# A change to a kernel

A Trainium2 kernel in Tile. Each change is traced through the code before it is run; then its result is given, and at the end why.

## The inputs

From the reference program:

~~~python
D_MODEL = 1024
BATCH = 1
SEQ = 1024
DEPTH = 1
DEC_BATCH = 8
DEC_SEQ = 1
PAST_LEN = 8192
PAGE_SIZE = 128
S5_WIDTH = D_MODEL // 2
S5_GROUP = 16
S5_GROUPS = S5_WIDTH // S5_GROUP
S5_STATE = 64
DT_MIN = 1e-3
DT_MAX = 1e-1
RWKV_HEAD = 64
RWKV_WIDTH = D_MODEL // 2
RWKV_HEADS = RWKV_WIDTH // RWKV_HEAD
W_LORA = 64
A_LORA = 64
G_LORA = 128
N_SHIFT = 3 * RWKV_WIDTH + W_LORA + A_LORA + G_LORA
RWKV_SPLITS = (RWKV_WIDTH, 2 * RWKV_WIDTH, 3 * RWKV_WIDTH, 3 * RWKV_WIDTH + W_LORA, 3 * RWKV_WIDTH + W_LORA + A_LORA)
N_IN = S5_WIDTH + N_SHIFT + 2 * D_MODEL
D_FF = 128 * ((8 * D_MODEL // 3 + 127) // 128)
N_MOD = 9
NORM_EPS = 1e-6
GN_EPS = 64e-5
kernel_name = 'hybrid_s5_rwkv7_macaron_adaln_step'
_first_inputs = setup_inputs
_narrow_inputs = setup_inputs
~~~

The reference program's inputs, by name, type and shape:

~~~text
x_prompt: float32 [1, 1024, 1024]
x_sample: float32 [8, 1, 1024]
c_prompt: float32 [1, 1024]
c_sample: float32 [8, 1024]
state_s5_re: float32 [8, 32, 64]
state_s5_im: float32 [8, 32, 64]
state_wkv: float32 [8, 8, 64, 64]
state_shift: float32 [8, 1792]
w_ada: float32 [1024, 9216]
b_ada: float32 [9216]
g_ffn1: float32 [1024]
g_mix: float32 [1024]
g_ffn2: float32 [1024]
g_final: float32 [1024]
ffn1_w1: float32 [1024, 2816]
ffn1_w3: float32 [1024, 2816]
ffn1_w2: float32 [2816, 1024]
ffn2_w1: float32 [1024, 2816]
ffn2_w3: float32 [1024, 2816]
ffn2_w2: float32 [2816, 1024]
w_in: float32 [1024, 4352]
mu_shift: float32 [1792]
s5_lam_re: float32 [32, 64]
s5_lam_im: float32 [32, 64]
s5_log_dt: float32 [32]
s5_b_re: float32 [32, 64, 16]
s5_b_im: float32 [32, 64, 16]
s5_c_re: float32 [32, 16, 64]
s5_c_im: float32 [32, 16, 64]
s5_d: float32 [512]
s5_glu_v: float32 [512, 1024]
s5_glu_g: float32 [512, 1024]
rwkv_w0: float32 [512]
rwkv_w2: float32 [64, 512]
rwkv_a0: float32 [512]
rwkv_a2: float32 [64, 512]
rwkv_g2: float32 [128, 512]
rwkv_k_k: float32 [512]
rwkv_k_a: float32 [512]
rwkv_r_k: float32 [8, 64]
rwkv_ln_w: float32 [512]
rwkv_ln_b: float32 [512]
rwkv_proj: float32 [512, 1024]
w_out: float32 [1024, 1024]
~~~

## The kernel

This version passes the check below. Parts that the changes do not touch are left out, as marked.

~~~python
import math
from contextlib import ExitStack
from itertools import chain, cycle
import numpy as np
import concourse.bacc as bacc
import concourse.bass as bass
import concourse.tile as tile
from concourse import mybir
from concourse.bass_utils import run_bass_kernel_spmd
F32 = mybir.dt.float32
F32R = mybir.dt.float32r
I32 = mybir.dt.int32
U32 = mybir.dt.uint32
AF = mybir.ActivationFunctionType
ALU = mybir.AluOpType
AX = mybir.AxisListType
PSUM = bass.MemoryType.PSUM
DRAM = bass.MemoryType.DRAM
P = 128
D = 1024
KD = D // P
NP = 1024
NB = 8
T = NP + NB
CH = T // 3
LP = NP - 2 * CH
FF = 2816
NF = FF // P
NORM_EPS = 1e-6
GN_EPS = 64e-5
HS = (slice(0, 64), slice(64, 128))
CF = (("ident", P), ("ones", P), ("bones", P), ("su", 64), ("ui", 64), ("up", P), ("i64", 64))
CF_W = sum(w for _, w in CF)
# ... lines 34 to 50 left out
def cs(c):
    return slice(c * CH, (c + 1) * CH)
class Net:
    def __init__(self, tc, ins, outs, ctx):
        self.tc = tc
        self.nc = tc.nc
        self.i = ins
        self.o = outs
        self.io = {**ins, **outs}
        self.ctx = ctx
        self.n = 0
        self.gates = {}
        self.a = {}
    def nm(self, s):
        self.n += 1
        return f"{s}_{self.n}"
    def pool(self, ctx, name, bufs=1, space=None, side=None):
        kw = dict(name=name, bufs=bufs)
        if space is not None:
            kw["space"] = space
        if space is not DRAM:
            kw["reuse_waits"] = "tile"
        if side is not None:
            kw["side"] = side
        return ctx.enter_context(self.tc.tile_pool(**kw))
    def t(self, pool, shape, tag, dt=F32, bufs=None):
        kw = {} if bufs is None else {"bufs": bufs}
        return pool.tile(list(shape), dt, name=self.nm(tag), tag=tag, **kw)
# ... lines 79 to 97 left out
    def split(self, hi, lo, src):
        nc = self.nc
        nc.scalar.copy(hi, src)
        nc.vector.tensor_sub(lo, src, hi.bitcast(F32))
    def wload(self, *srcs, pool=None):
        nc = self.nc
        wp, nw, rp, nr = pool or (self.wp if isinstance(self.wp, tuple) else next(self.wp))
        shape = [P] + list(srcs[0].shape[1:])
        n = shape[1]
        if len(srcs) > 1:
            shape[1] *= len(srcs)
        raw = self.t(rp or self.wp[0], shape, "wr", bufs=nr)
        hi = self.t(wp, shape, "wh", F32R, bufs=nw)
        lo = self.t(wp, shape, "wl", F32R, bufs=nw)
        for q, src in enumerate(srcs):
            nc.sync.dma_start(raw if len(srcs) == 1 else raw[:, q * n:(q + 1) * n], src)
        self.split(hi, lo, raw)
        return hi, lo
    def wcols(self, w, j, n=P, pool=None):
        return self.wload(w[:, j * n:(j + 1) * n].rearrange("(k p) f -> p k f", p=P), pool=pool)
    def dense(self, terms, c, cols=None, pt=None, ends=(True, True)):
        nc = self.nc
        cols = cs(c) if cols is None else cols
        n = cols.stop - cols.start
        pt = self.t(self.pp, [P, n], next(self.banks)) if pt is None else pt
        last = len(terms) - 1 if ends[1] else -1
        for q, (wh, wl, xh, xl) in enumerate(terms):
            nc.tensor.matmul(pt, wh, xh[:, cols], start=q == 0 and ends[0], stop=False)
            nc.tensor.matmul(pt, wh, xl[:, cols], start=False, stop=False)
            nc.tensor.matmul(pt, wl, xh[:, cols], start=False, stop=q == last)
        return pt
    def dense_first(self, ws, xh, xl, c, mid=None):
        nc = self.nc
        pts = [self.t(self.pp, [P, CH], next(self.banks)) for _ in ws]
        cols, last = cs(c), KD - 1
        for k in range(KD):
            if mid is not None and k == KD // 2:
                mid()
            for pt, (wh, wl) in zip(pts, ws):
                nc.tensor.matmul(pt, wh[:, k], xh[k][:, cols], start=k == 0, stop=False)
                nc.tensor.matmul(pt, wh[:, k], xl[k][:, cols], start=False, stop=False)
                nc.tensor.matmul(pt, wl[:, k], xh[k][:, cols], start=False, stop=k == last)
        return pts
    def tr(self, out, in_):
        k = in_.shape[0]
        self.nc.tensor.transpose(out, in_, self.ident[:k, :k])
    def ada_init(self, sp):
        nc, cp = self.nc, self.cp
        c9 = self.t(sp, [P, D], "xin", bufs=3)[0:9]
        nc.scalar.dma_start(c9[0:1, :], self.i["c_prompt"])
        nc.scalar.dma_start(c9[1:9, :], self.i["c_sample"])
        nc.scalar.activation(c9, c9, AF.Silu)
        ba = self.t(sp, [72, P], "ba")
        nc.scalar.dma_start(ba, self.i["b_ada"].rearrange("(m p) -> m p", p=P))
        gn = self.t(sp, [32, P], "gn")
        for q, g in enumerate(("g_ffn1", "g_mix", "g_ffn2", "g_final")):
            nc.scalar.dma_start(gn[8 * q:8 * q + 8, :], self.i[g].rearrange("(m p) -> m p", p=P))
        cT = self.t(cp, [P, KD, 32], "cT")
        nc.vector.memset(cT, 0.0)
        pt = self.t(self.pp, [P, KD, 9], "mm")
        for k in range(KD):
            self.tr(pt[:, k, :], c9[:, k * P:(k + 1) * P])
        nc.vector.tensor_copy(cT[:, :, 0:9], pt)
        self.cT = cT
        pt = self.t(self.pp, [P, 104], "mm")
        self.tr(pt[:, 0:72], ba)
        self.tr(pt[:, 72:104], gn)
        vb = self.t(cp, [P, 104], "vb")
        nc.vector.tensor_copy(vb, pt)
        self.bada = vb[:, 0:72]
        self.gn = vb[:, 72:104]
        self.mod = self.t(cp, [P, 72, 9], "mod")
    def ada_steps(self, strips, pool):
        nc = self.nc
        w = self.i["w_ada"]
        ng = len(strips)
        pt = self.t(self.pp, [P, 512], "ada")
        for k in range(KD):
            for g, c0 in enumerate(strips):
                wt = self.t(pool, [P, 512], "wada")
                nc.sync.dma_start(wt, w[k * P:(k + 1) * P, c0:c0 + 512])
                nc.tensor.matmul(pt[32 * g:32 * g + 32, :], self.cT[:, k, :], wt, start=k == 0, stop=k == KD - 1)
            if k < KD - 1:
                yield
        m = 32 * ng
        row = self.t(pool, [P, 512], "adarow", bufs=1)
        nc.vector.tensor_copy(row[:m], pt[:m])
        pq = self.t(self.pp, [P, 4, P], "ada")
        for q in range(4):
            self.tr(pq[:, q, :m], row[:m, q * P:(q + 1) * P])
        for g, c0 in enumerate(strips):
            m0 = c0 // P
            nc.vector.tensor_add(
                self.mod[:, m0:m0 + 4, :], pq[:, :, 32 * g:32 * g + 9],
                self.bada[:, m0:m0 + 4].unsqueeze(2).to_broadcast([P, 4, 9]))
        yield
    def norm_params(self, q, ks):
        nc = self.nc
        a = self.a[q]
        n = ks.stop - ks.start
        sc = self.mod[:, 24 * q + 8 + ks.start:24 * q + 8 + ks.stop, :]
        nc.vector.scalar_tensor_tensor(
            a[:, ks, :], sc, 1.0, self.gn[:, 8 * q + ks.start:8 * q + ks.stop].unsqueeze(2).to_broadcast([P, n, 9]),
            op0=ALU.add, op1=ALU.mult)
    def gate_params(self, q, mul):
        nc = self.nc
        if q not in self.gates:
            g = self.gates[q] = self.t(self.cp, [P, 8, 9], f"modG{q}")
            nc.vector.tensor_scalar(g, self.mod[:, 24 * q + 16:24 * q + 24, :], mul, None, op0=ALU.mult)
        return self.gates[q]
    def rsqrt(self, pt, scale, eps_col, pool, floor=None, n=CH, m=P, tmp=None, nv=1):
        nc = self.nc
        sfx = "" if n == CH else str(n)
        v = self.t(pool, [P, n], "rs_v" + sfx, bufs=3 if n == 1 else nv)[:m]
        y, a = (self.t(pool, [P, n], tmp or tag + sfx, bufs=1 if tmp is None and n > 1 else 3)[:m] for tag in ("rs_y", "rs_a"))
        if floor is None:
            e = self.eps[:m, eps_col:eps_col + 1]
            nc.vector.tensor_scalar(v, pt, scale, e, op0=ALU.mult, op1=ALU.add)
        else:
            nc.vector.tensor_scalar(v, pt, floor, None, op0=ALU.max)
        self.root(v, y, a)
        return v
    def root(self, v, y, a):
        nc = self.nc
        nc.scalar.activation(y, v, AF.Abs_reciprocal_sqrt)
        nc.vector.tensor_mul(a, y, y)
        nc.vector.scalar_tensor_tensor(a, a, -0.5, v, op0=ALU.mult, op1=ALU.mult)
        nc.vector.scalar_tensor_tensor(v, a, 1.5, y, op0=ALU.add, op1=ALU.mult)
    def square_chunk(self, h, c, pool):
        nc = self.nc
        acc = [None, None]
        for k in range(KD):
            sq = self.t(pool, [P, CH], "ss_sq" if k > 1 else f"ss_{k}", bufs=3 if k > 1 else 1)
            nc.scalar.activation(sq, h[k][:, cs(c)], AF.Square)
            if k < 2:
                acc[k] = sq
            else:
                nc.vector.tensor_add(acc[k % 2], acc[k % 2], sq)
        return acc
    def rstd_chunk(self, acc, pool, tag="mm", nv=1):
        nc = self.nc
        pt = self.t(self.pp, [P, CH], tag)
        for z in range(2):
            nc.tensor.matmul(pt, self.ones, acc[z], start=z == 0, stop=z == 1)
        return self.rsqrt(pt, 1.0 / D, 0, pool, tmp="ss_sq", nv=nv)
    def norm_apply(self, h, q, c, rs, xh, xl, pool, nt):
        nc, v = self.nc, self.nc.vector
        sh, a = self.mod[:, 24 * q:24 * q + 8, :], self.a[q]
        n = LP if c == 2 else CH
        ts = {}
        if c == 2:
            smp = self.t(pool, [P, KD, NB], "nm_s", bufs=1)
            for k in range(KD):
                nc.gpsimd.tensor_mul(smp[:, k], h[k][:, NP:], rs[:, n:])
            nc.gpsimd.tensor_mul(smp, smp, a[:, :, 1:9])
            nc.gpsimd.tensor_add(smp, smp, sh[:, :, 1:9])
        for k in range(KD + 1):
            if k < KD:
                t = ts[k] = self.t(pool, [P, CH], "nm_t", bufs=nt)
                x = h[k][:, cs(c)]
                v.scalar_tensor_tensor(t[:, :n], x[:, :n], a[:, k, 0:1], rs[:, :n], op0=ALU.mult, op1=ALU.mult)
                nc.scalar.activation(xh[k][:, cs(c)][:, :n], t[:, :n], AF.Identity, bias=sh[:, k, 0:1])
            if k:
                k, t = k - 1, ts.pop(k - 1)
                hi, lo = xh[k][:, cs(c)], xl[k][:, cs(c)]
                v.scalar_tensor_tensor(lo[:, :n], t[:, :n], sh[:, k, 0:1], hi[:, :n].bitcast(F32),
                                       op0=ALU.add, op1=ALU.subtract)
                if c == 2:
                    self.split(hi[:, n:], lo[:, n:], smp[:, k])
    def norm_steps(self, h, q, pool, params=True, nt=2, nv=1):
        self.a[q] = self.t(self.cp, [P, 8, 9], f"modA{q}")
        if params:
            self.norm_params(q, slice(0, 8))
        rs, sq = {}, {}
        def square(c):
            sq[c] = self.square_chunk(h, c, pool)
        def scale(c, tag):
            rs[c] = self.rstd_chunk(sq.pop(c), pool, tag, nv)
        return square, scale, lambda c, xh, xl: self.norm_apply(h, q, c, rs.pop(c), xh, xl, pool, nt)
    def resid(self, h, hin, pt, g, d, c):
        nc = self.nc
        np_ = LP if c == 2 else CH
        c0 = c * CH
        nc.vector.scalar_tensor_tensor(
            h[d][:, c0:c0 + np_], pt[:, :np_], g[:, d, 0:1], hin[d][:, c0:c0 + np_],
            op0=ALU.mult, op1=ALU.add)
        if c == 2:
            tm = self.t(self.cp, [P, NB], "resid_s", bufs=4)
            nc.vector.tensor_mul(tm, pt[:, LP:], g[:, d, 1:9])
            nc.vector.tensor_add(h[d][:, NP:], tm, hin[d][:, NP:])
    def ffn(self, h, q, w1, w3, w2, xh, xl, gp, groups, hooks=None, wp2=None, wide=None, wp1=None, ng=3):
        nc = self.nc
        def hidden(a1, a3, gh, gl, c, pts=None):
            p1, p3 = pts or [
                self.dense([(a[0][:, k], a[1][:, k], xh[k], xl[k]) for k in range(KD)], c) for a in (a1, a3)]
            s = self.t(gp, [P, CH], "silu", bufs=2)
            nc.scalar.activation(s, p1, AF.Silu)
            nc.vector.tensor_mul(s, s, p3)
            self.split(gh[:, cs(c)], gl[:, cs(c)], s)
            if hooks is not None:
                next(hooks, None)
        def out(b, gt, c, mid=None):
            g = self.gate_params(q, 0.5)
            for d in range(KD):
                if d == KD // 2 and mid is not None:
                    mid()
                ds_ = slice(d * P, (d + 1) * P)
                p2 = self.dense([(b[e][0][:, ds_], b[e][1][:, ds_], *gt[e]) for e in range(len(gt))], c)
                self.resid(h, h, p2, g, d, c)
        tiles = lambda: [self.t(gp, [P, T], tg, F32R, bufs=ng) for tg in ("gh", "gl")]
        load2 = lambda fs: [self.wload(w2[f * P:(f + 1) * P, :], pool=wp2) for f in fs]
        for fs in groups:
            aw, gt, b = {}, {}, None
            for step in wide or ("H.0", "H.1", "O0", "O1", "O2"):
                mid = None
                if isinstance(step, tuple):
                    step, mid = step
                if callable(step):
                    step()
                elif step[0] == "O":
                    b = b or load2(fs)
                    out(b, [gt[e] for e in range(len(fs))], int(step[1]), mid)
                else:
                    cc, e = step[1:].split(".")
                    if e == "+":
                        for e in (0, 1):
                            if e not in aw:
                                aw[e] = self.wcols(w1, fs[e]), self.wcols(w3, fs[e])
                                gt[e] = tiles()
                        pts = self.dense_first([*aw[0], *aw[1]], xh, xl, int(cc), mid)
                        for e in (0, 1):
                            hidden(*aw[e], *gt[e], int(cc), pts[2 * e:2 * e + 2])
                        continue
                    for e in (range(len(fs)) if e == "*" else (int(e),)):
                        if e not in aw:
                            aw[e] = self.wcols(w1, fs[e]), self.wcols(w3, fs[e], pool=wp1 if e else None)
                            gt[e] = tiles()
                        for c in (range(3) if cc == "" else (int(cc),)):
                            hidden(*aw[e], *gt[e], c)
    def load_x(self, h, g, pool):
        nc = self.nc
        xt = []
        n = 3 if g < 2 else 2
        for j in range(n):
            x = self.t(pool, [P, D], "xin", bufs=3)
            r0 = (3 * g + j) * P
            nc.sync.dma_start(x, self.i["x_prompt"][0, r0:r0 + P, :])
            xt.append(x)
        m = n * P
        if g == 2:
            xs = self.t(pool, [NB, D], "xin", bufs=3)
            nc.sync.dma_start(xs, self.i["x_sample"].rearrange("b s d -> (b s) d"))
            xt.append(xs)
            m += NB
        for k in range(KD):
            pt = self.t(self.pp, [P, 3 * P], "mm")
            for j, x in enumerate(xt):
                self.tr(pt[:, j * P:j * P + x.shape[0]], x[:, k * P:(k + 1) * P])
            dst = h[k][:, 3 * g * P:3 * g * P + m]
            if k % 2:
                nc.vector.tensor_copy(dst, pt[:, :m])
            else:
                nc.scalar.copy(dst, pt[:, :m])
    def final_out(self, h, c, pool, gf):
        nc, v = self.nc, self.nc.vector
        for t0 in range(c * CH, (c + 1) * CH, P):
            n = min(P, (c + 1) * CH - t0)
            m = min(n, NP - t0)
            ss = self.t(pool, [P, 2], "f_ss", bufs=3)[:n]
            pts = []
            for half in range(2):
                pt = self.t(self.pp, [P, 4, P], "mm")[:n]
                for j in range(4):
                    self.tr(pt[:, j, :], h[half * 4 + j][:, t0:t0 + n])
                pts.append(pt.rearrange("p j t -> p (j t)"))
                sq = self.t(pool, [P, 512], "f_sq", bufs=1)[:n]
                nc.scalar.activation(sq, pts[-1], AF.Square, accum_out=ss[:, half:half + 1])
            v.tensor_add(ss[:, 0:1], ss[:, 0:1], ss[:, 1:2])
            rs = self.rsqrt(ss[:, 0:1], 1.0 / D, 0, pool, n=1, m=n)
            for half in range(2):
                fs = slice(512 * half, 512 * half + 512)
                y = self.t(pool, [P, 512], "yout", bufs=4)[:n]
                if half:
                    nc.scalar.activation(y, pts[half], AF.Copy, scale=rs)
                    nc.gpsimd.tensor_mul(y, y, gf[:n, fs])
                else:
                    v.scalar_tensor_tensor(y, pts[half], rs, gf[:n, fs], op0=ALU.mult, op1=ALU.mult)
                nc.sync.dma_start(self.o["y_prompt"][0, t0:t0 + m, fs], y[:m])
                if m < n:
                    nc.sync.dma_start(self.o["y_sample"].rearrange("b s d -> (b s) d")[:, fs], y[m:])
    def exp_small(self, out, x, pool, n):
        nc = self.nc
# ... lines 390 to 428 left out
    def cmul(self, ore, oim, are, aim, bre, bim, t1, eng=None):
        e = eng or self.nc.vector
        e.tensor_mul(ore, are, bre)
        e.tensor_mul(t1, aim, bim)
        e.tensor_sub(ore, ore, t1)
        e.tensor_mul(oim, are, bim)
        e.tensor_mul(t1, aim, bre)
        e.tensor_add(oim, oim, t1)
    def s5_prep(self, sp):
# ... lines 438 to 503 left out
        bsrc = self.t(sp, [P, 2, 16, 16], "bsrc")
        for z, nm in enumerate(("s5_b_re", "s5_b_im")):
            nc.sync.dma_start(bsrc[:, z], i[nm].rearrange("(gp g2) n c -> (g2 n) gp c", g2=2))
        bb = self.t(sp, [P, 2, 16, 16], "bb")
        tb = self.t(sp, [P, 16, 16], "tb")
        bc = lambda a: a.unsqueeze(2).to_broadcast([P, 16, 16])
        self.cmul(bb[:, 0], bb[:, 1], bc(kre), bc(kim), bsrc[:, 0], bsrc[:, 1], tb)
        cT = self.t(sp, [P, 2, 16, 16], "cTs")
        for z, nm in enumerate(("s5_c_re", "s5_c_im")):
            src = i[nm].rearrange("g c n -> (g c) n")
            for qd in range(4):
                craw = self.t(sp, [P, 64], "craw", bufs=2)
# ... lines 516 to 524 left out
        for g in range(16):
# ... lines 526 to 545 left out
            for g2 in range(2):
                pk = self.t(self.pp, [16, P], "ada")
                rows = slice(64 * g2, 64 * g2 + 64)
                for z in range(2):
                    nc.tensor.matmul(pk, bb[rows, z, g, :],
# ... lines 551 to 565 left out
    def s5_quarter(self, qd, X, Xs, us, Z, h0, zs, dbc, pool, tag):
        nc, v = self.nc, self.nc.vector
        gs = slice(4 * qd, 4 * qd + 4)
        bp = self.t(pool, [P, 4, 2, P], "q_bp")
        co = self.t(pool, [P, 4, 2, 9, 16], "q_co")
# ... lines 571 to 589 left out
        S = self.t(pool, [P, 4, 2, 144], "q_S")
        for gp in range(4):
# ... lines 592 to 597 left out
        R = self.t(pool, [P, 4, 2, P], "q_R")
# ... lines 599 to 607 left out
        for gp in range(4):
# ... lines 609 to 611 left out
        H = self.t(pool, [P, 4, 2, P + 1], "q_H")
# ... lines 613 to 633 left out
        py = [self.t(self.pp, [P, 4, P], tag) for _ in range(2)]
        rows = (slice(0, 64), slice(64, 128))
        mm = lambda *a, **kw: nc.tensor.matmul(*a, skip_group_check=True, **kw)
        for g2 in range(2):
            for gp in range(4):
                g = 2 * gp + g2
                mm(py[g2][:, gp, :], uT[:, g, 0:P], mi[:, g, :], start=gp == 0, stop=False)
        for gp in range(4):
            for z in range(2):
                for g2 in range(2):
                    r = rows[g2]
                    mm(py[g2][:, gp, :], H[r, gp, z, 0:P], co[r, gp, z, 1:9, :].rearrange("p t c -> p (t c)"),
                       start=False, stop=z == 1)
        for g2 in range(2):
# ... lines 648 to 654 left out
        for g2 in range(2):
            for gp in range(4):
                g = 2 * gp + g2
                mm(pz[g2][:, gp, :], uT[:, g, 128:136], mi[:, g, 0:16], start=gp == 0, stop=False)
        for gp in range(4):
            for z in range(2):
                for g2 in range(2):
                    r = rows[g2]
                    mm(pz[g2][:, gp, :], h0q[r, z, gp, :], co[r, gp, z, 1, :], start=False, stop=z == 1)
        for g2 in range(2):
            v.tensor_mul(zq[:, g2], xsq[:, g2], dq[0:NB, g2])
# ... lines 666 to 668 left out
    def s5_mix(self, X, usT, zout, pool, tag="mm"):
# ... lines 670 to 674 left out
        h0 = self.t(pool, [P, 2, NB, 16], "s5_h0", bufs=1)
        for z, nm in enumerate(("state_s5_re", "state_s5_im")):
            hr = self.t(pool, [P, P], "s5_hr", bufs=1)
            nc.scalar.dma_start(hr, i[nm].rearrange("b (gp g2) n -> (b gp) (g2 n)", g2=2))
            pt = self.t(self.pp, [P, P], tag)
            self.tr(pt, hr)
# ... lines 681 to 696 left out
        Z = self.t(pool, [P, 8, 512], "s5_Z", bufs=1)
        for qd in range(4):
            self.s5_quarter(qd, X, Xs, us, Z, h0, zs, dbc, pool, tag)
        for ct in range(4):
            z = self.t(pool, [P, T], "s5_z", bufs=1)
            for hf in range(2):
                pt = self.t(self.pp, [P, 4, P], tag)
                for q in range(4):
                    self.tr(pt[:, q, :], Z[:, hf * 4 + q, ct * P:(ct + 1) * P])
                nc.scalar.copy(z[:, 0:NP].rearrange("p (q t) -> p t q", t=8)[:, hf * 4:hf * 4 + 4, :], pt)
            pt = self.t(self.pp, [P, NB], tag)
            self.tr(pt, zs[:, ct * P:(ct + 1) * P])
# ... lines 709 to 719 left out
    def rw_init(self, rows, keep, tag):
        nc, v, i = self.nc, self.nc.vector, self.i
        for q, nm in enumerate(("rwkv_w0", "rwkv_a0", "rwkv_k_k", "rwkv_k_a", "rwkv_ln_w", "rwkv_ln_b")):
            nc.sync.dma_start(rows[4 * q:4 * q + 4, :], i[nm].rearrange("(p c) -> p c", c=P))
        nc.sync.dma_start(rows[24:28, :], i["rwkv_r_k"].rearrange("(p h) c -> p (h c)", h=2))
        pt = self.t(self.pp, [P, 28], tag)
# ... lines 726 to 729 left out
        self.rv = {n: vec[:, 4 * q:4 * q + 4] for q, n in
                   enumerate(("w0", "a0", "kk", "ka", "lnw", "lnb", "rk", "ka1"))}
        wa2 = self.t(keep, [P, T], "rw_wa2")[:, 0:1024].rearrange("p (z f) -> p z f", z=2)
        nc.gpsimd.memset(wa2, 0.0)
# ... lines 734 to 738 left out
    def rw_clear(self, pool):
        nc = self.nc
        zero = self.t(pool, [64, 4, 64], "kf", bufs=2)
        nc.gpsimd.memset(zero, 0.0)
        for tri in self.sInv:
            for x in tri[1:]:
                for h in range(2):
                    nc.sync.dma_start(self.inv_half(x, h), zero)
    def rw_lora(self, wad, gd):
        nc = self.nc
        nc.scalar.activation(wad[0:64, :], wad[0:64, :], AF.Tanh)
        nc.scalar.activation(gd, gd, AF.Sigmoid)
        self.wad, self.sgd = wad, gd
    @staticmethod
    def inv_half(x, h):
        return x.rearrange("(j h r) -> j h r", j=4, h=2)[:, h, 0:4096].rearrange("j (p c) -> p j c", c=64)
    @staticmethod
    def inv_diag(x):
        return x.rearrange("(q r) -> q r", r=1040)[:, 0:1024].rearrange("q (t s) -> q t s", s=64)[:, :, 0:16]
    def rw_decay(self, sw, tmp, r, exps):
        nc, v = self.nc, self.nc.vector
        one = self.ones[:, 0:1]
        nc.scalar.activation(sw, sw, AF.Tanh, scale=0.5 * math.exp(-0.5))
        nc.scalar.activation(r, sw, AF.Square)
        nc.scalar.activation(tmp, r, AF.Square)
# ... lines 764 to 773 left out
    def rw_part(n):
        pp, qd = divmod(n, 8)
        return slice(128 * qd, 128 * qd + 128), [(2 * pp + a, slice(128 * a, 128 * a + 128)) for a in range(2)]
# ... lines 777 to 796 left out
        def scan(dst):
            def f(e, r):
                v.memset(dst[:, :, 0:1], 0.0)
                v.tensor_mul(dst[:, :, 1:65], c3(e), c3(r))
                fl = dst.rearrange("p c t -> p (c t)")
                v.tensor_tensor_scan(fl, fl, self.first, 0.0, op0=ALU.mult, op1=ALU.add)
            return f
# ... lines 804 to 819 left out
    def rw_solve(self, n, q, pool):
        nc, v, gp = self.nc, self.nc.vector, self.nc.gpsimd
# ... lines 822 to 828 left out
        R = self.t(pool, [P, 4, 2, 64], "R", bufs=1)
        W = self.t(pool, [P, 4, 2, 2, 64], "W", bufs=4)
# ... lines 831 to 897 left out
    def rw_quad(self, n, sv, pool):
# ... lines 899 to 914 left out
        WS = self.t(pool, [P, 4, P], "WS", bufs=2)
# ... lines 916 to 919 left out
        SUV = self.t(pool, [P, 4, 2, 2, 64], "SUV", bufs=2)
# ... lines 921 to 926 left out
        X, Y = sv["X"], sv["Y"]
        i64 = self.k["i64"].unsqueeze(1).to_broadcast([P, 4, 64])
        def prod(l, r, to=HS):
            pt = self.t(self.pp, [P, 4, 64], "qd")
            for j in range(4):
                for hs, t in zip(HS, to):
                    nc.tensor.matmul(pt[t, j], l[hs, j], r[hs, j], start=True, stop=True)
            return pt
# ... lines 935 to 941 left out
        Y = Y2
        return dict(W=sv["W"], WS=WS, rs=sv["rs"], Y=Y, SUV=SUV, dT=sv["dT"], bon=bon)
    def rw_chain(self, m, nxt, pool):
        nc, v = self.nc, self.nc.vector
        py = self.t(self.pp, [P, 2, 4, 64], "y")
        pc = self.t(self.pp, [P, 4, 2, 64], "ch")
        mm = nc.tensor.matmul
        SUV, W, WS, Y, rs = (m[x] for x in ("SUV", "W", "WS", "Y", "rs"))
        hh = list(zip(range(2), HS, HS[::-1]))
        for c in range(2):
# ... lines 952 to 972 left out
            for a, j in js:
                for h, hs, op in hh:
                    mm(py[hs, 0, j], W[:, j, 1, h], SUV[:, j, h, 1], start=c == 0 and a == 0, stop=False,
                       skip_group_check=True)
            for a, j in js:
                for h, hs, op in hh:
                    mm(py[hs, 0, j], rs[hs, j], SUV[hs, j, h, 0], start=False, stop=True, skip_group_check=True)
        return py
    def rw_tail(self, n, py, bon, pool):
        nc, v = self.nc, self.nc.vector
        tok, pairs = self.rw_part(n)
        s1 = self.t(pool, [P, 4], "t_s1")
        bc = lambda x: x.unsqueeze(2).to_broadcast([P, 4, 64])
        v.reduce_sum(s1, py[:, 0], axis=AX.X)
        v.tensor_scalar(s1, s1, 1.0 / 64, None, op0=ALU.mult)
        y = self.t(pool, [P, 4, 64], "t_y")
        v.tensor_sub(y, py[:, 0], bc(s1))
        sq = self.t(pool, [P, 4, 64], "t_o", bufs=1)
        nc.scalar.activation(sq, y, AF.Square)
# ... lines 992 to 1002 left out
        for p, ts in pairs:
            nc.scalar.activation(o[:, ts], pt[:, ts], AF.Identity, scale=self.rv["lnw"][:, p:p + 1],
                                 bias=self.rv["lnb"][:, p:p + 1])
        v.tensor_add(o, o, bon)
# ... lines 1007 to 1011 left out
    def rw_run(self, pool):
        nc, v = self.nc, self.nc.vector
        q, sv, mq = {}, {}, {}
        def quad(n):
            mq[n] = self.rw_quad(n, sv.pop(n), pool)
            if n % 8 == 0:
                for h, hs in enumerate(HS):
                    for a in range(2):
                        v.memset(mq[n]["SUV"][hs, 2 * a, h, 0], 0.0)
# ... lines 1021 to 1023 left out
        for s in range(-6, 16):
# ... lines 1025 to 1048 left out
            if s >= 0:
                for _ in tail:
                    pass
            if n < 16:
                q[n] = next(prep)
# ... lines 1054 to 1069 left out
    def rw_sample_vectors(self, pool):
        nc, v = self.nc, self.nc.vector
        smp = slice(NP, T)
        sm = self.sm = self.t(pool, [P, 12, NB, 4], "sm")
        mx = self.t(pool, [P, 3, 4, NB], "smm")
# ... lines 1075 to 1084 left out
        for p in range(4):
            pc = slice(p * P, (p + 1) * P)
            for z in range(2):
                nc.tensor.matmul(pt[:, z, p], self.wa2[:, z, pc], self.wad[:, smp], start=True, stop=True)
        perm = lambda x: x.rearrange("p a b -> p b a")
        v.tensor_add(sw, perm(pt[:, 0]), bc("w0"))
        v.tensor_add(b, perm(pt[:, 1]), bc("a0"))
        nc.scalar.activation(sw, sw, AF.Sigmoid)
        nc.scalar.activation(b, b, AF.Sigmoid)
# ... lines 1094 to 1115 left out
    def rw_sample(self, pool, keep):
        nc, v = self.nc, self.nc.vector
        smp = slice(NP, T)
        nkk, dec, b, kp, r, vv, kf, sw, tmp, e, y, bon = (self.sm[:, q] for q in range(12))
        fl = lambda x: x.rearrange("p a b -> p (a b)")
        bc = lambda x: self.rv[x].unsqueeze(1).to_broadcast([P, NB, 4])
        perm = lambda x: x.rearrange("p a b -> p b a")
        ps = lambda shape: self.t(self.pp, shape, self.stag)
        st = lambda nm: self.io[nm].rearrange("b h i j -> (b h) (i j)")
        S = []
        for ib in range(2):
# ... lines 1127 to 1139 left out
        for ib in range(2):
            si = S[ib]
            i16 = slice(16 * ib, 16 * ib + 16)
            row = lambda q: vec[:, q].unsqueeze(1).to_broadcast([P, 16, 64])
            col = lambda x: x.unsqueeze(2).to_broadcast([P, 16, 64])
# ... lines 1145 to 1213 left out
    def rwkv_tiles(self, js, xh, xl, pool, dst=None, after=None, offset=0, woff=0):
        nc, v = self.nc, self.nc.vector
        with self.tc.high_priority(offset=woff):
            ws = [self.wcols(self.i["w_in"], 4 + j) for j in js]
        for c in range(3):
            pts = self.dense_first(ws, xh, xl, c) if len(js) == 3 else None
            for q, (j, w) in enumerate(zip(js, ws)):
                pt = pts[q] if pts else self.dense([(w[0][:, k], w[1][:, k], xh[k], xl[k]) for k in range(KD)], c)
                with self.tc.high_priority(offset=offset):
                    cur = self.t(pool, [P, CH + 1], "gate")
                    if c == 0:
# ... lines 1225 to 1228 left out
                    if c < 2:
                        v.tensor_copy(self.edge[:, j:j + 1], cur[:, CH:])
                    to = (dst or {}).get(j)
                    d = self.t(pool, [P, CH + 1], "gate")[:, 0:CH] if to is None else to[:, cs(c)]
                    n = LP if c == 2 else CH
# ... lines 1234 to 1238 left out
                    if to is None:
                        nc.sync.dma_start(self.sMix[j][:, cs(c)], d)
                if after is not None:
                    after(c, q)
    def shift_out(self, pool):
        nc = self.nc
        for j in range(0, 14, 2):
            so = self.t(pool, [P, CH], "silu", bufs=2)[0:9, 0:256]
            pt = self.t(self.pp, [9, 2, P], "mm")
            for q in range(2):
                self.tr(pt[:, q, :], self.last[:, j + q, :])
            nc.scalar.copy(so.rearrange("b (j c) -> b j c", c=P), pt)
            nc.sync.dma_start(self.o["shift_prompt"][:, j * P:(j + 2) * P], so[0:1])
            nc.sync.dma_start(self.o["shift_sample"][:, j * P:(j + 2) * P], so[1:9])
    def s5_in(self, xh, xl, X, usT, pool):
# ... lines 1254 to 1259 left out
        def proj(cols):
            pt = self.t(self.pp, [P, 512], "mm")
            for k in range(KD):
                a, b = xh[k][:, cols], xl[k][:, cols]
                nc.tensor.matmul(pt, a, ws[k][0], start=k == 0, stop=False)
                nc.tensor.matmul(pt, a, ws[k][1], start=False, stop=False)
                nc.tensor.matmul(pt, b, ws[k][0], start=False, stop=k == KD - 1)
            return pt
        for s in range(8):
            pt = proj(slice(s, NP, 8))
            nc.scalar.copy(X[:, :, s, :], pt.rearrange("p (g c) -> p g c", c=16))
        pt = proj(slice(T - P, T))
        us = self.t(pool, [P, 512], "s5_us", bufs=1)
        v.tensor_copy(us, pt)
        pq = self.t(self.pp, [P, 4, P], "mm")
        for ct in range(4):
            self.tr(pq[:, ct, :], us[:, ct * P:(ct + 1) * P])
        v.tensor_copy(usT, pq[:, :, P - NB:])
    def gate_tiles(self, js, xh, xl, pool, after=None, hooks=None, woff=0):
        nc = self.nc
        with self.tc.high_priority(offset=woff):
            ws = [self.wcols(self.i["w_in"], 18 + j) for j in js]
        for c in range(3):
            for j, w in zip(js, ws):
# ... lines 1284 to 1286 left out
                nc.sync.dma_start(self.sGate[j][:, cs(c)], g)
                if hooks is not None:
                    next(hooks, None)
            if after is not None:
                after(c)
    def glu_load(self, d):
        col = lambda nm: self.i[nm][:, d * P:(d + 1) * P].rearrange("(k p) f -> p k f", p=P)
        return self.wload(col("s5_glu_v"), col("s5_glu_g"))
    def glu_tile(self, d, w, z, pool, pool2=None, hooks=None):
        nc, v = self.nc, self.nc.vector
        hi, lo = w
        for c in range(3):
# ... lines 1299 to 1301 left out
            pv = self.dense([(hi[:, k], lo[:, k], *z[k]) for k in range(4)], c)
            ga = self.t(pool2 or pool, [P, CH + 1], "gate")[:, 0:CH]
            nc.sync.dma_start(ga, self.sGate[d][:, cs(c)])
            v.tensor_mul(sg, sg, pv)
            v.tensor_mul(sg, sg, ga)
            (nc.gpsimd if pool2 else nc.sync).dma_start(self.sMs[d][:, cs(c)], sg)
            if hooks is not None:
                next(hooks, None)
    def merge(self, h, o, mtile, pools, wps, before, after, half):
        nc, v = self.nc, self.nc.vector
        g = self.gate_params(1, 1.0)
        ms, b = [], []
        for d in range(KD):
            if d % 2 == 0:
                w = self.wcols(self.i["rwkv_proj"], d // 2, 2 * P)
            hi, lo = (x[:, :, d % 2 * P:d % 2 * P + P] for x in w)
            mh, ml = mtile(d), mtile(d)
# ... lines 1319 to 1329 left out
            if d in (1, 3):
                b = [self.wload(self.i["w_out"][e * P:(e + 1) * P, :], pool=wps[1]) for e in (d - 1, d)]
                for c in range(3):
                    for e in range(KD):
                        ds_ = slice(e * P, (e + 1) * P)
                        p2 = self.dense([(w[0][:, ds_], w[1][:, ds_], *m) for w, m in zip(b, ms)], c)
                        self.resid(h, h, p2, g, e, c)
                ms = []
        bs = []
        for hf in range(2):
            fs = slice(512 * hf, 512 * hf + 512)
            for d in (4, 6):
                hi, lo = self.wload(*(self.i["w_out"][e * P:(e + 1) * P, fs].unsqueeze(1) for e in (d, d + 1)), pool=wps[hf])
                bs += [(hi[:, q], lo[:, q]) for q in range(2)]
        for hf in range(2):
            b = bs[4 * hf:4 * hf + 4]
            col = lambda e: [(w[0][:, e * P:(e + 1) * P], w[1][:, e * P:(e + 1) * P], *m) for w, m in zip(b, ms)]
            for c in range(3):
                if (hf, c) == (0, 0):
                    pts = [self.t(self.pp, [P, CH], next(self.banks)) for _ in range(4)]
                    for q in (slice(0, 2), slice(2, 4)):
                        for e in range(4):
                            self.dense(col(e)[q], c, pt=pts[e], ends=(q.start == 0, q.stop == 4))
                for e in range(4):
                    if hf == 1 and e == 3:
                        half(c)
                    p2 = pts[e] if (hf, c) == (0, 0) else self.dense(col(e), c)
                    self.resid(h, h, p2, g, 4 * hf + e, c)
                if hf == 1:
                    after(c)
class PsumTags:
    def __init__(self, net, ctx, name, bufs):
        self.pool = net.pool(ctx, name, 1, PSUM)
        self.bufs = bufs
    def tile(self, shape, dt, name=None, tag=None):
        return self.pool.tile(shape, dt, name=name, tag=tag, bufs=self.bufs[tag])
def hybrid_step(tc, ins, outs):
    with ExitStack() as ctx:
        N = Net(tc, ins, outs, ctx)
        nc = tc.nc
        N.consts()
        N.dp = N.pool(ctx, "scratch", 1, DRAM)
        N.sMix = [N.t(N.dp, [P, T], f"sMix{j}") for j in range(12)]
        N.sGate = [N.t(N.dp, [P, T], f"sGate{j}") for j in range(16)]
        N.sMs = [N.t(N.dp, [P, T], f"sMs{j}") for j in range(8)]
        N.sInv = [[N.t(N.dp, [32 * 1040], f"sInv{j}{z}") for z in range(3)] for j in range(4)]
        N.sS = N.t(N.dp, [64, 384], "sS")
        sH = [N.t(N.dp, [P, T], f"sH{k}") for k in range(KD)]
        sZ = [N.t(N.dp, [P, T], f"sZ{k}") for k in range(4)]
        sO = N.sO = [N.t(N.dp, [P, T], f"sO{k}") for k in range(4)]
        xp = N.pool(ctx, "x")
        def xtiles(side):
            return [N.t(xp, [P, T], f"x{side}", F32R, bufs=8) for _ in range(8)]
        s1, bg, nm = ExitStack(), ExitStack(), ExitStack()
        w1 = N.pool(s1, "w1")
        N.wp = w1, 3, w1, 2
        N.banks = cycle(["mm"])
        N.pp = PsumTags(N, s1, "pp1", {"mm": 6, "ada": 2})
        hp = N.pool(s1, "h1")
        h = [N.t(hp, [P, T], f"h{k}") for k in range(KD)]
        ml = N.pool(ctx, "mixv", side="right")
        adap = N.pool(bg, "ada", 6, side="right")
        xh, xl = xtiles("a"), xtiles("b")
        lp, np_ = N.pool(nm, "ld", 1, side="right"), N.pool(nm, "nm1", side="right")
        gp = N.pool(s1, "g1")
        w123 = lambda n: [ins[f"ffn{n}_w{j}"] for j in (1, 3, 2)]
        groups = [(f, f + 1) for f in range(0, NF, 2)]
        N.ada_init(lp)
        N.load_x(h, 0, lp)
        square, scale, apply = N.norm_steps(h, 0, np_, params=False, nt=3, nv=2)
        for hf in range(2):
            for _ in N.ada_steps([hf * 512, 1024 + hf * 512], adap):
                pass
            N.norm_params(0, slice(4 * hf, 4 * hf + 4))
            if hf == 0:
                square(0)
                scale(0, "mm")
                N.load_x(h, 1, lp)
        def chunk(c):
            def f():
                if c == 2:
                    N.load_x(h, 2, lp)
                square(c)
                scale(c, "mm")
                apply(c, xh, xl)
            return f
        def background():
            for _ in range(3):
                yield
            for q, _ in enumerate(N.ada_steps([2048, 2560], adap)):
                if q % 3 == 2:
                    yield
            for r in range(3):
                yield from N.ada_steps([3072 + 2048 * r + 512 * q for q in range(4)], adap)
            N.mix_init(ml, s5p)
            yield from N.s5_prep(s5p)
        hooks = background()
        apply(0, xh, xl)
        N.ffn(h, 0, *w123(1), xh, xl, gp, groups[:1], hooks, wide=(
            "H0.0", chunk(1), "H1.0", chunk(2), "H2.0", "H.1", "O0", "O1", "O2"))
        nm.close()
        s5p = N.pool(bg, "s5p", side="right")
        N.ffn(h, 0, *w123(1), xh, xl, gp, groups[1:-1], hooks)
        for _ in hooks:
            pass
        bg.close()
        s2 = ExitStack()
        mp = N.pool(s2, "mix", 4, side="right")
        w2 = N.pool(s2, "w2", side="right")
        w1x = N.pool(s1, "w1x", side="right"), 1, None, 2
        square, scale, apply = N.norm_steps(h, 1, N.pool(s1, "nm2"))
        N.ffn(h, 0, *w123(1), xh, xl, gp, groups[-1:], wp2=(w2, 2, None, 2), wp1=w1x, wide=(
            "H0.*", "O0", lambda: square(0), "H1.0", lambda: scale(0, "ada"), lambda: apply(0, xh, xl), "H1.1",
            "O1", lambda: square(1), "H2.0", lambda: scale(1, "ada"), "H2.1",
            "O2", lambda: square(2), lambda: apply(1, xh, xl)))
        N.mix_src = lambda p, w, tok: N.sMix[w * 4 + p][:, tok]
        def late(c, q):
            if (c, q) == (0, 1):
                scale(2, "ada")
                apply(2, xh, xl)
                for k in range(KD):
                    nc.sync.dma_start(sH[k], h[k])
        N.rwkv_tiles((4, 0, 8), xh, xl, mp, after=late)
        s1.close()
        w2 = w2, 2, N.pool(s2, "w2r", side="right"), 1
        N.wp = w2
        wl = N.pool(s2, "lora", side="right")
        wad = N.t(wl, [P, T], "wad")
        gd = N.t(wl, [P, T], "gd")
        with ExitStack() as st:
            N.pp = PsumTags(N, st, "pp2", {"mm": 4, "s5": 4})
            with ExitStack() as s5:
                sp = N.pool(s5, "s5")
                X = N.t(sp, [P, 32, 8, 16], "s5_X")
                usT = N.t(sp, [P, 4, NB], "s5_usT")
                with ExitStack() as s5w:
                    N.rwkv_tiles((12, 13), xh, xl, mp, {12: wad, 13: gd})
                    w5 = N.pool(s5w, "w5")
                    N.wp = w5, 5, w5, 2
                    N.rw_lora(wad, gd)
                    N.rw_init(N.t(mp, [P, CH + 1], "gate")[0:28, 0:P], wl, "mm")
                    N.s5_in(xh, xl, X, usT, N.pool(s5w, "s5i"))
                    N.wp = w2
                N.s5_mix(X, usT, lambda ct, z: nc.sync.dma_start(sZ[ct], z), N.pool(s5, "s5m"), "s5")
            for q in (5, 1, 9, 6, 2, 10):
                N.rwkv_tiles((q,), xh, xl, mp, offset=30000)
        sp = ExitStack()
        N.pp = PsumTags(N, sp, "pp3", {"mm": 2, "sv": 2, "qd": 2, "ch": 1, "y": 1})
        with ExitStack() as st:
            rp = N.pool(st, "rw")
            N.rw_clear(rp)
            mark = tc.tile_snap_priority()
            for q in (7, 3, 11):
                N.rwkv_tiles((q,), xh, xl, mp, offset=30000, woff=30000)
            with tc.high_priority(offset=tc.tile_snap_priority() - mark + 10000):
                N.rw_run(rp)
        for j in range(14):
            N.gate_tiles((j,), xh, xl, mp, woff=tc.tile_snap_priority() - mark + 20000)
        def reload(tiles, src, c):
            for k in range(4):
                raw = N.t(mp, [P, CH + 1], "gate")[:, 0:CH]
                nc.sync.dma_start(raw, src[k][:, cs(c)])
                N.split(tiles[2 * k][:, cs(c)], tiles[2 * k + 1][:, cs(c)], raw)
        def reload_z(c):
            with tc.high_priority(offset=30000):
                reload(xh, sZ, c)
        N.banks = cycle(["mm", "sv", "mm", "qd"])
        mg = N.pool(s2, "mg", 3, side="right")
        st = ExitStack()
        N.stag = "ch"
        hooks = chain(N.rw_sample_vectors(wl), N.rw_sample(N.pool(st, "sm", side="right"), wl))
        next(hooks)
        N.gate_tiles((14, 15), xh, xl, mp, reload_z, hooks)
        z, o = (list(zip(x[0::2], x[1::2])) for x in (xh, xl))
        gw = {0: N.glu_load(0)}
        def glu(d, pool2=None):
            if d + 1 < KD:
                gw[d + 1] = N.glu_load(d + 1)
            N.glu_tile(d, gw.pop(d), z, mp, pool2, hooks)
        for d in range(2):
            glu(d)
        sp.close()
        N.banks = cycle(["mm"])
        N.pp = PsumTags(N, ctx, "pp4", {"mm": 7, "sm": 1})
        N.stag = "sm"
        for c in range(2):
            reload(xl, sO, c)
        for d in range(2, KD - 1):
            glu(d, mg)
        for _ in hooks:
            pass
        st.close()
        reload(xl, sO, 2)
        glu(KD - 1, mg)
        w3 = N.pool(ctx, "w3")
        w3 = w3, 2, w3, 1
        hp = N.pool(ctx, "h3")
        h = [N.t(hp, [P, T], f"h3{k}") for k in range(KD)]
        load_h = lambda: [nc.sync.dma_start(h[k], sH[k]) for k in range(KD)]
        with ExitStack() as nm:
            square, scale, apply = N.norm_steps(h, 2, N.pool(nm, "nm3"))
            new = []
            def norm3(c):
                if not new:
                    new.extend((xtiles("b"), xtiles("a")))
                scale(c, "sm")
                apply(c, *new)
            with ExitStack() as st:
                m3 = N.pool(st, "m3", 5)
                old = iter(("wad", "gd", "rw_wa2"))
                def mt(d):
                    if d < 4:
                        return N.t(xp, [P, T], "xa", F32R, bufs=8)
                    tag = next(old, None)
                    return N.t(m3, [P, T], "m3", F32R) if tag is None else N.t(wl, [P, T], tag, F32R)
                N.merge(h, o, mt, (mp, mg), (w2, w3), load_h, square, lambda c: norm3(0) if c == 1 else None)
            s2.close()
            xh, xl = new
            wp = [N.pool(ctx, f"wF2{q}", side="right") for q in range(2)]
            N.wp = cycle([(wp[q], 2, wp[0], 2) for q in (0, 0, 1, 1)])
            N.ffn(h, 2, *w123(2), xh, xl, N.pool(nm, "g20"), groups[:1], wp2=w3, ng=2, wide=(
                ("H0.+", lambda: norm3(1)), ("H1.+", lambda: norm3(2)), "H2.*", "O0", "O1", "O2"))
        gp = N.pool(ctx, "g2")
        N.ffn(h, 2, *w123(2), xh, xl, gp, groups[1:-1], wp2=w3)
        N.shift_out(gp)
        fp = N.pool(ctx, "fin")
        gf = N.t(fp, [P, D], "gf")
        nc.sync.dma_start(gf, ins["g_final"].rearrange("(o c) -> o c", o=1).to_broadcast([P, D]))
        fin = lambda c: lambda: N.final_out(h, c, fp, gf)
        N.ffn(h, 2, *w123(2), xh, xl, gp, groups[-1:], wp2=w3, wide=(
            "H0.*", "H1.*", "O0", "H2.0", fin(0), "H2.1", "O1", fin(1), "O2", fin(2)))
_OUTS = (
    ("y_prompt", (1, NP, D)), ("y_sample", (NB, 1, D)),
# ... lines 1563 to 1567 left out
def kernel(**inputs):
    arrays = {n: np.ascontiguousarray(a) for n, a in inputs.items()}
    arrays["k_cf"] = host_consts()
    nc = bacc.Bacc("TRN2", target_bir_lowering=False, num_devices=1)
    ins = {n: nc.dram_tensor(n, a.shape, mybir.dt.from_np(a.dtype), kind="ExternalInput").ap()
           for n, a in arrays.items()}
    outs = {n: nc.dram_tensor(n, s, F32, kind="ExternalOutput").ap() for n, s in _OUTS}
    with tile.TileContext(nc) as tc:
        hybrid_step(tc, ins, outs)
    res = run_bass_kernel_spmd(nc, [arrays], core_ids=[0])
    r = res.results[0]
    return tuple(np.asarray(r[n]) for n, _ in _OUTS)
~~~

## The check

Each version is built for the chip and then run in the instruction-level simulator with its race detector on. The run must end, and the outputs must be finite and agree with the reference within bounds. A version can fail by a data race, a semaphore race, a deadlock, NaN or inf, wrong values, a read of memory that it has not written, or a refusal by the build. The simulator fills memory that was never written with NaN and refuses most reads of bytes that still belong to an earlier tile. Tile gives a tile its slot at its first write; tiles of one tag take their slots in the order in which the code first writes them, while other ready work may be reordered; a deadlock over slots is found when the kernel is built.

## Change 1, to the kernel above

~~~diff
--- before.py
+++ after.py
@@ -285,7 +285,7 @@
             tm = self.t(self.cp, [P, NB], "resid_s", bufs=4)
             nc.vector.tensor_mul(tm, pt[:, LP:], g[:, d, 1:9])
             nc.vector.tensor_add(h[d][:, NP:], tm, hin[d][:, NP:])
-    def ffn(self, h, q, w1, w3, w2, xh, xl, gp, groups, hooks=None, wp2=None, wide=None, wp1=None, ng=3):
+    def ffn(self, h, q, w1, w3, w2, xh, xl, gp, groups, hooks=None, wp2=None, wide=None, wp1=None, ng=3, aw=None):
         nc = self.nc
         def hidden(a1, a3, gh, gl, c, pts=None):
             p1, p3 = pts or [
@@ -307,7 +307,7 @@
         tiles = lambda: [self.t(gp, [P, T], tg, F32R, bufs=ng) for tg in ("gh", "gl")]
         load2 = lambda fs: [self.wload(w2[f * P:(f + 1) * P, :], pool=wp2) for f in fs]
         for fs in groups:
-            aw, gt, b = {}, {}, None
+            aw, gt, b = aw or {}, {}, None
             for step in wide or ("H.0", "H.1", "O0", "O1", "O2"):
                 mid = None
                 if isinstance(step, tuple):
@@ -328,12 +328,14 @@
                         for e in (0, 1):
                             hidden(*aw[e], *gt[e], int(cc), pts[2 * e:2 * e + 2])
                         continue
-                    for e in (range(len(fs)) if e == "*" else (int(e),)):
+                    by_k = e[-1] == "+"
+                    for e in (range(len(fs)) if e == "*" else (int(e[0]),)):
                         if e not in aw:
                             aw[e] = self.wcols(w1, fs[e]), self.wcols(w3, fs[e], pool=wp1 if e else None)
+                        if e not in gt:
                             gt[e] = tiles()
                         for c in (range(3) if cc == "" else (int(cc),)):
-                            hidden(*aw[e], *gt[e], c)
+                            hidden(*aw[e], *gt[e], c, self.dense_first(aw[e], xh, xl, c) if by_k else None)
     def load_x(self, h, g, pool):
         nc = self.nc
         xt = []
@@ -1391,24 +1393,27 @@
         adap = N.pool(bg, "ada", 6, side="right")
         xh, xl = xtiles("a"), xtiles("b")
         lp, np_ = N.pool(nm, "ld", 1, side="right"), N.pool(nm, "nm1", side="right")
-        gp = N.pool(s1, "g1")
         w123 = lambda n: [ins[f"ffn{n}_w{j}"] for j in (1, 3, 2)]
         groups = [(f, f + 1) for f in range(0, NF, 2)]
         N.ada_init(lp)
         N.load_x(h, 0, lp)
         square, scale, apply = N.norm_steps(h, 0, np_, params=False, nt=3, nv=2)
-        for hf in range(2):
-            for _ in N.ada_steps([hf * 512, 1024 + hf * 512], adap):
-                pass
-            N.norm_params(0, slice(4 * hf, 4 * hf + 4))
-            if hf == 0:
-                square(0)
-                scale(0, "mm")
-                N.load_x(h, 1, lp)
+        aw = {}
+        with ExitStack() as a0:
+            ada0 = N.pool(a0, "ada0", 12)
+            for hf in range(2):
+                for _ in N.ada_steps([hf * 512, 1024 + hf * 512], ada0):
+                    pass
+                N.norm_params(0, slice(4 * hf, 4 * hf + 4))
+                if hf == 0:
+                    square(0)
+                    scale(0, "mm")
+                    aw[0] = N.wcols(ins["ffn1_w1"], 0), N.wcols(ins["ffn1_w3"], 0)
+        w1x = N.pool(nm, "w1x0"), 1, None, 2
+        aw[1] = N.wcols(ins["ffn1_w1"], 1), N.wcols(ins["ffn1_w3"], 1, pool=w1x)
         def chunk(c):
             def f():
-                if c == 2:
-                    N.load_x(h, 2, lp)
+                N.load_x(h, c, lp)
                 square(c)
                 scale(c, "mm")
                 apply(c, xh, xl)
@@ -1425,9 +1430,10 @@
             yield from N.s5_prep(s5p)
         hooks = background()
         apply(0, xh, xl)
-        N.ffn(h, 0, *w123(1), xh, xl, gp, groups[:1], hooks, wide=(
-            "H0.0", chunk(1), "H1.0", chunk(2), "H2.0", "H.1", "O0", "O1", "O2"))
+        N.ffn(h, 0, *w123(1), xh, xl, N.pool(nm, "g10"), groups[:1], hooks, aw=aw, ng=2, wide=(
+            "H0.0+", chunk(1), "H0.1", "H1.0", chunk(2), "H2.0", "H1.1", "H2.1", "O0", "O1", "O2"))
         nm.close()
+        gp = N.pool(s1, "g1")
         s5p = N.pool(bg, "s5p", side="right")
         N.ffn(h, 0, *w123(1), xh, xl, gp, groups[1:-1], hooks)
         for _ in hooks:
~~~

### Trace

1. The diff, hunk by hunk.
 - `ffn` signature: a new parameter `aw=None`.
 - `for fs in groups:` body: `aw, gt, b = {}, {}, None` becomes `aw, gt, b = aw or {}, {}, None`. This touches the dictionary of w1/w3 weight tiles (tags `wh`, `wl`).
 - Step parser: `by_k`, `int(e[0])`, a separate `if e not in gt`, and `dense_first` results handed to `hidden` (PSUM tag `mm`).
 - Setup: `g1` is removed from its early place. A left pool `ada0` of 12 holds `wada` and `adarow`. `load_x(h, 1, lp)` leaves the loop. Early `aw[0]` goes into `w1`, `aw[1]` into `w1` plus a new `w1x0` in `nm`.
 - `chunk(c)` now loads x for every c.
 - The first `ffn` call gets pool `g10`, `aw=aw`, `ng=2` and new steps. `g1` is opened after `nm.close()`.

2. Pools and space. Left side order is x, w1, h1, nm1, then `ada0`, closed by its `with` before `w1x0` opens, then `g10`. The removed `g1` held 6 x 4128 + 2 x 1376 = 27520 bytes in this phase. `ada0` needs 12 x 2048 + 2048 = 26624. `w1x0` holds one `wh` and one `wl` of 4096 each, since its `wr` goes to `rp or self.wp[0]`, which is `w1`: 8192. `g10` holds 4 x 4128 + 2752 = 19264. The sum is 27456, 64 bytes under the old 27520. `nm.close()` unwinds `g10`, `w1x0`, `nm1` and `ld`, each on top of its side. `g1` then takes the place with 27520 again. Space does not grow.

3. Step parsing. For `"H0.0+"`, `step[1:].split(".")` gives `cc="0"`, `e="0+"`. It is not equal to `"+"`, so the earlier branch is skipped; `by_k` is True and `int(e[0])` is 0. For `"H0.1"`, `by_k` is False. For `"H.1"`, `cc=""` and `e="1"`, so all three chunks run. For `"H0.*"`, `e[-1]` is `"*"`. The `"+"` steps of ffn2 still reach the `continue`. `dense_first(aw[0], xh, xl, 0)` walks two pairs and returns two PSUM tiles, which `p1, p3 = pts or [...]` unpacks. Parsing is sound.

4. First `ffn` call, `groups[:1]`. `aw` arrives with keys 0 and 1, so no w1 or w3 load runs in the steps; `gt` is filled by its own test. `wh` tiles in `w1` are `aw[0][0]`, `aw[0][1]`, `aw[1][0]`, exactly 3 of 3 slots; `aw[1][1]` sits in `w1x0`. After H1.1 and H2.1, `load2` asks for two more, which wait for the last uses of the oldest tiles. Those uses all stand earlier in the code. `gh` and `gl` use 2 of 2. Does any chunk get read before it is written? `chunk(1)` loads, squares, scales and applies before `"H0.1"` and `"H1.0"`; `chunk(2)` stands before `"H2.0"`. `load_x` writes columns 384g onward: g=0 covers 0:384 and CH is 344, so `square(0)` is served; chunk 1 spans 344:688, within g 0 and 1; chunk 2 spans 688:1032, where g=1 ends at 768 and g=2 writes the rest. This call is complete.

5. `norm_params(0, ...)` writes `self.a[0]`, created by `norm_steps` before the loop, from `self.mod` columns of that half's strips. With hf=0, strips 0 and 1024 give m0 0..3 and 8..11; with hf=1, 4..7 and 12..15. Shift and scale of norm 0 are complete before `apply(0, xh, xl)`. The twelve `wada` buffers are ordinary rotating slots, with 16 tiles per call. Nothing is lost here.

6. Second call: `N.ffn(h, 0, *w123(1), xh, xl, gp, groups[1:-1], hooks)`. NF is 22, so `groups` has 11 entries and this slice has 9. No `aw` is passed.
 - Trip 1, fs=(2, 3): `None or {}` gives `{}`. H.0 fills `aw[0]`, H.1 fills `aw[1]`.
 - Trip 2, fs=(4, 5): the name `aw` is the local that trip 1 filled. A dictionary with two keys is true, so `aw or {}` returns that same dictionary. Is there any line that empties it between trips? None: the only assignments are at the loop head and `aw[e] = ...`. So `if e not in aw` is False for both e.
 - Trips 3 to 9, the last fs=(18, 19), behave alike. Columns of w1 and w3 for f=4..19 are never loaded, while `load2(fs)` does load w2 rows for each trip.
 So the arithmetic is wrong in any schedule that could run: gate and up values of f=2, 3 would meet w2 rows of f=4 to 19. Whether a schedule exists is the next question.

7. Slots in that call. N.wp is `w1, 3, w1, 2`, so `wh` has three slots. Trip 1 writes `wh` in this order: A = w1 f=2, B = w3 f=2, C = w1 f=3, D = w3 f=3. D is the fourth and needs a slot that A, B or C frees. The slot frees when all accessors of A are done. Before the change these ended with H.0 of trip 1. Now A is also read by `nc.tensor.matmul(pt, wh, xh[:, cols], ...)` in H.0 of trips 2 to 9.
 Can trip 2's H.0 run ahead of D? Its `pt` is a tile of `mm`, whose tiles are first written in code order. H.1 of trip 1 stands before it, and there p3 of each chunk is first written by a matmul whose stationary operand is D's data. So trip 2's PSUM tile waits for p3 of trip 1, p3 waits for D, D waits for A's release, and A's release waits for trip 2's matmul. The circle closes. Six `mm` banks do not help, because the block is the first-write order, not the count.

8. Remaining places. The ffn2 call with `groups[1:-1]` also gets no `aw` and carries the same dictionary from trip to trip, with N.wp two slots per pool entry. The calls with `groups[:1]` and `groups[-1:]` have one trip and are unaffected. `hooks` still runs three empty yields first; the number of `hidden` calls in the first call remains six. `w1x` later, with its own name, is opened in `s1` on the right after `bg.close()`, independent of `w1x0`. s5_prep is partly left out; the diff does not alter it.

9. Weighing. The carried dictionary is certain. It would give wrong values if the kernel ran, but the slot cycle of step 7 exists on every schedule and is met when the kernel is built, so no output should be reached. The forecast is a deadlock over the `wh` slots of `w1` in trip 1 of the second FFN call.

Verdict before the run: it deadlocks (chance of passing: 3 in 100).

### Result

The version deadlocked.

~~~text
DeadlockException: Deadlock detected!
Tile wr_391_1802 (needed by I-1805, InstDMACopy from kernel.py::113) is waiting for a slot of tag 'wr' of pool 'w1' (bufs=2); all of that tag's slots are held by wr_362_1587, wr_388_1796.
Tile wh_363_1588 (needed by I-1591, InstTensorCopy from kernel.py::100) is waiting for a slot of tag 'wh' of pool 'w1' (bufs=3); all of that tag's slots are held by wh_331_1367, wh_334_1373, wh_360_1582.
If the tiles on a line above must be live at the same time, raise bufs= for their tag or give some of them another tag.
  line 1581, in kernel: with tile.TileContext(nc) as tc:
~~~

## Trying a fix

Steps 6 and 7 found this fault. In tag `wh` of `w1` (bufs=3), `wh_331_1367`, `wh_334_1373` and `wh_360_1582` are A, B and C; `wh_363_1588` is D. The `wr` line follows from it: `wr_362_1587` awaits D's split, so `wr_391_1802` of `load2` starves. The early weights must serve one trip only.

~~~diff
--- before.py
+++ after.py
@@ -286,5 +286,5 @@
             nc.vector.tensor_mul(tm, pt[:, LP:], g[:, d, 1:9])
             nc.vector.tensor_add(h[d][:, NP:], tm, hin[d][:, NP:])
-    def ffn(self, h, q, w1, w3, w2, xh, xl, gp, groups, hooks=None, wp2=None, wide=None, wp1=None, ng=3, aw=None):
+    def ffn(self, h, q, w1, w3, w2, xh, xl, gp, groups, hooks=None, wp2=None, wide=None, wp1=None, ng=3, early=None):
         nc = self.nc
         def hidden(a1, a3, gh, gl, c, pts=None):
@@ -308,5 +308,5 @@
         load2 = lambda fs: [self.wload(w2[f * P:(f + 1) * P, :], pool=wp2) for f in fs]
         for fs in groups:
-            aw, gt, b = aw or {}, {}, None
+            aw, early, gt, b = early or {}, None, {}, None
             for step in wide or ("H.0", "H.1", "O0", "O1", "O2"):
                 mid = None
@@ -1431,5 +1431,5 @@
         hooks = background()
         apply(0, xh, xl)
-        N.ffn(h, 0, *w123(1), xh, xl, N.pool(nm, "g10"), groups[:1], hooks, aw=aw, ng=2, wide=(
+        N.ffn(h, 0, *w123(1), xh, xl, N.pool(nm, "g10"), groups[:1], hooks, early=aw, ng=2, wide=(
             "H0.0+", chunk(1), "H0.1", "H1.0", chunk(2), "H2.0", "H1.1", "H2.1", "O0", "O1", "O2"))
         nm.close()
~~~

Each trip now starts from an empty `aw`, except the one that receives the early weights, so A is last read in H.0 of its own trip and D gets its slot. The same line mends the second FFN's nine-trip call. No pool or byte is added. The remaining risk is a fault that the deadlock hid in the new opening, where `ada0`, `w1x0` and `g10` share bytes in turn; the order of uses there shows no cycle, so a pass is likely. Chance of passing: 88 in 100.

The patched version passed the check.

The run confirms that the carried dictionary was the fault: with `aw` no longer read back at the loop head, the build orders both multi-trip calls and the outputs agree; the patched version was not run on a chip. The failing call received no early weights; it carried on the dictionary that its own first trip had filled. The patch cures the fault and gives up no part of the change, since the first call still receives its early weights.

## Why change 1 failed

The deciding rule comes from the code and the stated first-write order: a tile's slot is free only after the tile's last reader, so no reader of the tile may have to wait for a write that itself needs that slot. Before the change the loop head built a literal `{}` in each trip. Every trip thus loaded its own w1 and w3 columns, and its tiles had their last reads within the trip.

On a chip. The build stops while the instructions are being ordered, so no program exists and nothing reaches a chip.

The trace in hindsight. The forecast was right, and by the real cause. The deciding steps 6 and 7 hold: the carried dictionary and the cycle over three `wh` slots. Step 2 is wrong to list `nm1` in the left side order: the code opens it with `side="right"`. Its byte sums do not count `nm1`, so they stand. Recounted: the space sum of 27456 against 27520 bytes, the 9 groups from (2, 3) to (18, 19) and the six `hidden` calls of the first call. The result settles that the build stops before the stale weights of step 6 can give a value; those wrong values were not run. Step 8 named the same carry in the second FFN's `groups[1:-1]` call, which the failing build did not show apart; the patched version lacks it, since each of those trips starts from `{}` too.

To carry over. When a parameter is added to seed a dictionary that a loop resets on each trip, check that no trip receives back the dictionary that an earlier trip filled, as happens where the loop head reads the seed from the same name that it assigns the dictionary to. Then count the slots of the tag whose tiles would stay live across trips.
